# A change to a kernel

A Trainium2 kernel in Tile for eight cores. Each change is traced through the code before it is run; then its result is given, and at the end why.

## The inputs

From the reference program:

~~~python
D_MODEL = 1024
BATCH = 1
SEQ = 512
DEPTH = 1
DIFF_HEADS = 4
DIFF_HD = 64
DIFF_VD = 2 * DIFF_HD
DIFF_W = DIFF_HEADS * DIFF_VD
NSA_HEADS = 8
NSA_KV = 2
NSA_GQ = NSA_HEADS // NSA_KV
NSA_HD = 64
NSA_W = NSA_HEADS * NSA_HD
MIX_W = DIFF_W + NSA_W
CMP_LEN = 32
CMP_STRIDE = 16
CMP_HIDDEN = 256
SLC_BLOCK = 64
SLC_TOPK = 16
WINDOW = 512
Q_BLOCK = 128
SLC_Q_CHUNK = 64
N_BUCKETS = 32
MAX_DISTANCE = 128
N_BIAS_HEADS = DIFF_HEADS + NSA_HEADS
D_FF = -(-8 * D_MODEL // (3 * 256)) * 256
NSA_KV_W = NSA_KV * NSA_HD
N_IN = 3 * DIFF_HEADS * 2 * DIFF_HD + NSA_W + 6 * NSA_KV_W + 3 * NSA_HEADS
NEG = -1e30
EPS = 1e-6
kernel_name = "hymba_diff_nsa_block"
_drawn_inputs = setup_float32
def setup_float32(seed: int = 0) -> dict:
    key = jax.random.key(0)
    ks = jax.random.split(key, 24)
    f32 = jnp.float32
    nrm = lambda k, shape, s: (jax.random.normal(k, shape, f32) * s)
    gain = lambda k, shape: 1.0 + 0.05 * jax.random.normal(k, shape, f32)
    L = DEPTH
    return {
        "x": jax.random.normal(ks[0], (BATCH, SEQ, D_MODEL), f32),
        "norm1": gain(ks[1], (L, D_MODEL)),
        "w_in": nrm(ks[2], (L, D_MODEL, N_IN), D_MODEL ** -0.5),
        "lambda_q1": nrm(ks[3], (L, DIFF_HD), 0.1),
        "lambda_k1": nrm(ks[4], (L, DIFF_HD), 0.1),
        "lambda_q2": nrm(ks[5], (L, DIFF_HD), 0.1),
        "lambda_k2": nrm(ks[6], (L, DIFF_HD), 0.1),
        "diff_subln": gain(ks[7], (L, DIFF_VD)),
        "cmp_pos_k": nrm(ks[8], (L, CMP_LEN, NSA_HD), 0.5),
        "cmp_w1_k": nrm(ks[9], (L, CMP_LEN * NSA_HD, CMP_HIDDEN), (CMP_LEN * NSA_HD) ** -0.5),
        "cmp_w2_k": nrm(ks[10], (L, CMP_HIDDEN, NSA_HD), CMP_HIDDEN ** -0.5),
        "cmp_pos_v": nrm(ks[11], (L, CMP_LEN, NSA_HD), 0.5),
        "cmp_w1_v": nrm(ks[12], (L, CMP_LEN * NSA_HD, CMP_HIDDEN), (CMP_LEN * NSA_HD) ** -0.5),
        "cmp_w2_v": nrm(ks[13], (L, CMP_HIDDEN, NSA_HD), CMP_HIDDEN ** -0.5),
        "nsa_norm": gain(ks[14], (L, NSA_W)),
        "w_out": nrm(ks[15], (L, MIX_W, D_MODEL), MIX_W ** -0.5),
        "norm2": gain(ks[16], (L, D_MODEL)),
        "w_gate": nrm(ks[17], (L, D_MODEL, D_FF), D_MODEL ** -0.5),
        "w_up": nrm(ks[18], (L, D_MODEL, D_FF), D_MODEL ** -0.5),
        "w_down": nrm(ks[19], (L, D_FF, D_MODEL), D_FF ** -0.5),
        "rel_bias": nrm(ks[20], (N_BUCKETS, N_BIAS_HEADS), 0.5),
        "final_norm": gain(ks[21], (D_MODEL,)),
    }
def setup_float32(seed=0):
    import zlib
    import numpy as np
    out = dict(_drawn_inputs(seed))
    spreads = {}
    factors = {'lambda_q1': 4.361, 'lambda_k1': 3.167, 'lambda_q2': 8.0}
    for name, (base, spread) in spreads.items():
        noise = np.random.default_rng([zlib.crc32(name.encode()), seed]).standard_normal(out[name].shape)
        drawn = base * np.exp(spread * noise) if base else spread * noise
        out[name] = __import__('jax').numpy.asarray(drawn.astype(out[name].dtype))
    for name, factor in factors.items():
        out[name] = (out[name] * factor).astype(out[name].dtype)
    return out
def setup_inputs():
    return {k: jnp.asarray(v).astype(jnp.bfloat16) for k, v in setup_float32(0).items()}
~~~

## The kernel

This version passes the check below.

~~~python
import math
from contextlib import ExitStack
import ml_dtypes
import numpy as np
import concourse.bass as bass
from concourse.masks import make_identity
from concourse import mybir
AF = mybir.ActivationFunctionType
ALU = mybir.AluOpType
AX = mybir.AxisListType
BF = mybir.dt.bfloat16
F32 = mybir.dt.float32
C8 = ("core_a", "core_b", "hbm")
RG = [list(range(8))]
NEG = -1e30
EPS = 1e-6
def input_shard_spec():
    return {
        "cmp_w1_k": (None, None, C8),
        "cmp_w1_v": (None, None, C8),
        "w_gate": (None, None, C8),
        "w_up": (None, None, C8),
        "w_down": (None, C8, None),
    }
def _bucket(d):
    if d < 16:
        return d
    return min(31, 16 + int(math.log(d / 16) / math.log(8) * 16))
def _tables():
    eye = np.eye(128, dtype=np.float32)
    anti = eye[::-1].copy()
    t = np.arange(512).reshape(4, 128).T
    n = np.arange(32)
    ok = (n[None, None, :] * 16 + 31 <= t[:, :, None]) & (n < 31)
    cmask = np.where(ok, 0.0, NEG).astype(np.float32)
    has = (t >= 31).astype(np.float32)
    hot = np.zeros((128, 384), np.float32)
    for m in range(383):
        d = 255 - m
        if d < 0:
            hot[32, m] = NEG
        else:
            hot[_bucket(d), m] += 1.0
            hot[31, m] -= 1.0
    sel = np.zeros((128, 2, 32), np.float32)
    for p in range(128):
        for b in range(2):
            sel[p, b, b * 16 + p % 16] = 1.0
    selx = np.zeros((128, 2, 2, 32), np.float32)
    for hf in range(2):
        for bp in range(2):
            for m in range(32):
                selx[hf * 64 + bp * 32 + m, bp, hf, m] = 1.0
    cst = np.concatenate([anti, sel.reshape(128, 64), selx.reshape(128, 128), cmask.reshape(128, 128), has], axis=1)
    per = np.zeros((8, 128, 68), np.float32)
    for c in range(8):
        g = c // 4
        for d in range(64):
            per[c, g * 64 + d, d] = 1.0
        per[c, g * 64:(g + 1) * 64, 64] = 0.125
        per[c, :, 65] = 1.0 - (c % 2)
        per[c, :, 66] = -float(c % 2)
    i = np.arange(128)
    pair = np.concatenate([
        (i[:, None] % 64 == i[None, :64]),
        (i[:, None] % 32 == i[None, :] % 32),
        (i[:, None] % 64 == i[None, :] % 64) & (i[:, None] < 64),
        (i[:, None] % 64 == i[None, :] % 64),
    ], axis=1).astype(np.float32)
    b = ml_dtypes.bfloat16
    return hot[:33].astype(b), cst.astype(b), per.astype(b), pair
def kernel(tc, ins, outs):
    nc = tc.nc
    out = outs[0]
    hot_np, cst_np, per_np, pair_np = _tables()
    hot_d = nc.inline_tensor(hot_np, name="c_hot")
    cst_d = nc.inline_tensor(cst_np, name="c_cst")
    per_d = nc.inline_tensor(per_np, name="c_per")
    pair_d = nc.inline_tensor(pair_np, name="c_pair")
    PE, DVE, ACT, POOL, SP = nc.tensor, nc.vector, nc.scalar, nc.gpsimd, nc.sync
    with ExitStack() as es:
        sb = es.enter_context(tc.sbuf_pool(name="sb", bufs=1))
        wk = es.enter_context(tc.sbuf_pool(name="wk", bufs=3))
        pmm = es.enter_context(tc.psum_pool(name="pmm", bufs=4))
        ptp = es.enter_context(tc.psum_pool(name="ptp", bufs=2))
        po = es.enter_context(tc.psum_pool(name="po", bufs=2))
        dp = es.enter_context(tc.tile_pool(name="dr", bufs=1, space=bass.MemoryType.DRAM))
        kvT = sb.tile([128, 6, 512], BF, name="kvT")
        gall = sb.tile([64, 8, 64], BF, name="gall")
        dall = sb.tile([64, 8, 128], BF, name="dall")
        nall = sb.tile([64, 8, 64], BF, name="nall")
        hall = [sb.tile([128, 8, 4, 64], BF, name=f"hall{i}") for i in range(2)]
        rball = sb.tile([128, 8, 64], F32, name="rball")
        dr = [sb.tile([128, 2, 1024], BF, name=f"drr{z}") for z in range(2)]
        yall = [sb.tile([128, 2, 1024], BF, name=f"yall{z}") for z in range(2)]
        shared = [kvT, gall, dall, nall, hall[0], hall[1], rball, dr[0], dr[1], yall[0], yall[1]]
        ces = ExitStack()
        cc = ces.enter_context(tc.collective(replica_groups=RG, shared_outs=[t[:] for t in shared], sems=len(shared)))
        sem_of = {id(t): cc.sems[i] for i, t in enumerate(shared)}
        total = {}
        def send(dst_tile, dst, src, done=True, **kw):
            key = id(dst_tile)
            inc = cc.remote_dma_broadcast_einops(dst, src, remote_sem=sem_of[key], **kw)
            total[key] = total.get(key, 0) + inc
            if done:
                cc.wait_inc(sem_of[key], total[key], acquire=[dst_tile[:]])
        es.enter_context(tc.manual_schedule())
        xt = sb.tile([128, 4, 1024], BF, name="xt")
        xv = ins["x"][0].rearrange("(b p) d -> p b d", p=128)
        grow = sb.tile([8, 128], BF, name="grow")
        hot = sb.tile([33, 384], BF, name="hot_t")
        tab = sb.tile([33, 2], BF, name="tab")
        DVE.memset(tab[:], 1.0)
        ident = sb.tile([128, 128], BF, name="ident")
        make_identity(nc, ident[:])
        nhalf = sb.tile([128, 64], F32, name="nhalf")
        DVE.memset(nhalf[:], -0.5)
        def filler(n, src, cols):
            scr = ptp.tile([128, 512], F32, name="tp")
            for _ in range(n):
                PE.matmul(scr[:, 0:cols], lhsT=ident[:], rhs=src[:, 0:cols], start=True, stop=True)
        ppid = POOL.partition_id()
        POOL.dma_start(out=tab[0:32, 0:1], in_=ins["rel_bias"][:, bass.ds(ppid + 4, 1)])
        POOL.dma_start(out=tab[0:32, 1:2], in_=ins["rel_bias"][:, bass.ds(ppid // 2, 1)])
        identf = sb.tile([128, 128], F32, name="identf")
        make_identity(nc, identf[:])
        lamv = sb.tile([64, 4], BF, name="lamv")
        for i, nm in enumerate(["lambda_q1", "lambda_k1", "lambda_q2", "lambda_k2"]):
            POOL.dma_start(out=lamv[:, i:i + 1], in_=ins[nm][0].rearrange("(p o) -> p o", o=1))
        SP.dma_start(out=xt[:, 0], in_=xv[:, 0])
        SP.dma_start(out=grow[:], in_=ins["norm1"][0].rearrange("(j p) -> j p", p=128))
        SP.dma_start(out=xt[:, 1], in_=xv[:, 1])
        SP.dma_start(out=hot[:], in_=hot_d[:, :])
        SP.dma_start(out=xt[:, 2], in_=xv[:, 2])
        SP.dma_start(out=xt[:, 3], in_=xv[:, 3])
        pid = SP.partition_id()
        w3 = ins["w_in"][0].rearrange("(a p) d -> p a d", p=128)
        wA = sb.tile([128, 8, 6, 16], BF, name="wA")
        srcA = w3[:, :, 2048:2816].rearrange("p a (u s) -> p a u s", u=6)[:, :, :, bass.ds(pid * 16, 16)]
        for u in range(6):
            SP.dma_start(out=wA[:, :, u], in_=srcA[:, :, u])
        wB = sb.tile([128, 8, 128], BF, name="wB")
        SP.dma_start(out=wB[:, :, 0:64], in_=w3[:, :, bass.ds(pid * 64, 64)])
        SP.dma_start(out=wB[:, :, 64:128], in_=w3[:, :, bass.ds(pid * 64 + 512, 64)])
        fs = sb.tile([2, 384], BF, name="fs")
        fd = dp.tile([2, 384], BF, name="fd")
        wV = sb.tile([128, 8, 131], BF, name="wV")
        wC = sb.tile([128, 8, 64], BF, name="wC")
        per = sb.tile([128, 68], BF, name="per")
        cst = sb.tile([128, 452], BF, name="cst")
        anti = cst[:, 0:128]
        sel = cst[:, 128:192].rearrange("p (b m) -> p b m", b=2)
        selx = cst[:, 192:320].rearrange("p (b h m) -> p b h m", b=2, h=2)
        cmask = cst[:, 320:448].rearrange("p (b n) -> p b n", b=4)
        hascmp = cst[:, 448:452]
        selg = per[:, 0:64]
        def rsqrt(dst, ss, n, scale, cols):
            tmp = wk.tile([128, 8], F32, name="rs_tmp")
            DVE.tensor_scalar(tmp[0:n, 0:cols], ss, scale, EPS, op0=ALU.mult, op1=ALU.add)
            POOL.tensor_tensor(dst, tmp[0:n, 0:cols], nhalf[0:n, 0:cols], op=ALU.pow)
        hT = sb.tile([128, 8, 512], BF, name="hT")
        ss1 = sb.tile([128, 4], F32, name="ss1")
        rs1 = sb.tile([128, 4], F32, name="rs1")
        g1f = sb.tile([128, 8], F32, name="g1f")
        tps = [[pmm.tile([128, 4, 256], BF, name="mm") for _ in range(2)] for _ in range(2)]
        filler(10, ident, 128)
        for b in range(4):
            for j in range(8):
                PE.transpose(tps[b // 2][j // 4][:, j % 4, (b % 2) * 128:(b % 2) * 128 + 128],
                             xt[:, b, j * 128:(j + 1) * 128], ident[:])
            if b == 0:
                pgn = ptp.tile([128, 8], BF, name="tp")
                PE.transpose(pgn[:], grow[:], ident[0:8, 0:8])
                DVE.tensor_copy(g1f[:], pgn[:])
            if b == 1:
                filler(1, xt[:, 0], 512)
            junk = wk.tile([128, 1024], BF, name="junk")
            ACT.activation(junk[:], xt[:, b], AF.Square, accum_out=ss1[:, b:b + 1])
            if b % 2:
                for j in range(8):
                    DVE.tensor_scalar(hT[:, j, (b // 2) * 256:(b // 2) * 256 + 256], tps[b // 2][j // 4][:, j % 4],
                                      g1f[:, j:j + 1], None, op0=ALU.mult)
                    if j == 1:
                        rsqrt(rs1[:, b - 1:b + 1], ss1[:, b - 1:b + 1], 128, 1.0 / 1024, 2)
        pos = sb.tile([32, 2, 64], BF, name="pos")
        POOL.dma_start(out=pos[:, 0, :], in_=ins["cmp_pos_k"][0])
        POOL.dma_start(out=pos[:, 1, :], in_=ins["cmp_pos_v"][0])
        grow2 = sb.tile([13, 128], BF, name="grow2")
        gains = sb.tile([128, 13], F32, name="gains")
        POOL.dma_start(out=grow2[0:8], in_=ins["norm2"][0].rearrange("(j p) -> j p", p=128))
        POOL.dma_start(out=grow2[8:12], in_=ins["nsa_norm"][0].rearrange("(j p) -> j p", p=128))
        POOL.dma_start(out=grow2[12:13], in_=ins["diff_subln"][0:1, :])
        w2 = sb.tile([64, 8, 64], BF, name="w2")
        POOL.dma_start(out=w2[0:32], in_=ins["cmp_w2_k"][0].rearrange("(r p) d -> p r d", p=32))
        POOL.dma_start(out=w2[32:64], in_=ins["cmp_w2_v"][0].rearrange("(r p) d -> p r d", p=32))
        pF = ptp.tile([2, 384], F32, name="tp")
        PE.matmul(pF[:], lhsT=tab[:], rhs=hot[:], start=True, stop=True)
        ACT.copy(fs[:], pF[:])
        SP.dma_start(out=fd[:], in_=fs[:])
        SP.dma_start(out=wV[:, :, 0:128], in_=w3[:, :, bass.ds((pid // 2) * 128 + 1024, 128)])
        SP.dma_start(out=wV[:, :, 128:131], in_=w3[:, :, bass.ds(pid * 3 + 2816, 3)])
        SP.dma_start(out=wC[:], in_=w3[:, :, bass.ds(pid * 64 + 1536, 64)])
        SP.dma_start(out=per[:], in_=per_d[bass.ds(pid, 1), :, :].rearrange("o p c -> (o p) c"))
        SP.dma_start(out=cst[:], in_=cst_d[:, :])
        T3 = sb.tile([128, 2, 256], BF, name="T3")
        fa = fd[:]
        for i in (1, 0):
            SP.dma_start(out=T3[:, i, :],
                         in_=bass.AP(tensor=fa.tensor, offset=fa.offset + i * 384, ap=[[1, 128], [1, 256]]))
        w1 = sb.tile([128, 2, 16, 32], BF, name="w1")
        wo = sb.tile([128, 8, 1024], BF, name="wo")
        wos = ins["w_out"][0].rearrange("(j p) d -> p j d", p=128)
        wg = sb.tile([128, 8, 352], BF, name="wg")
        wgs = ins["w_gate"][0].rearrange("(j p) d -> p j d", p=128)
        wu = sb.tile([128, 8, 352], BF, name="wu")
        wus = ins["w_up"][0].rearrange("(j p) d -> p j d", p=128)
        wd = sb.tile([128, 3, 1024], BF, name="wd")
        wds = ins["w_down"][0, 0:256].rearrange("(k p) d -> p k d", p=128)
        xo = sb.tile([128, 512], BF, name="xo")
        pairm = sb.tile([128, 448], F32, name="pairm")
        gf = sb.tile([128, 256], BF, name="gf")
        big = [(wo[:, 2 * z:2 * z + 2], wos[:, 2 * z:2 * z + 2]) for z in range(4)]
        for z in range(2):
            big.append((wg[:, 4 * z:4 * z + 4], wgs[:, 4 * z:4 * z + 4]))
            big.append((wu[:, 4 * z:4 * z + 4], wus[:, 4 * z:4 * z + 4]))
        big += [(wd[:, 0], wds[:, 0]), (wd[:, 1], wds[:, 1]), (wd[0:96, 2], ins["w_down"][0, 256:352])]
        def prefetch(n=1):
            for _ in range(n):
                dst, src = big.pop(0)
                ix = (slice(0, 1),) + (0,) * (len(dst.shape) - 2) + (slice(0, 1),)
                DVE.memset(dst[ix], 0.0)
                SP.dma_start(out=dst, in_=src)
        def early_big(n):
            for _ in range(n):
                dst, src = big.pop(0)
                SP.dma_start(out=dst, in_=src)
        def late_small():
            xs = ins["x"][0].rearrange("(b s p) (h c) -> s h b p c", b=4, p=16, h=2)
            for h in range(2):
                SP.dma_start(out=xo[64 * h:64 * h + 64], in_=xs[bass.ds(pid, 1), h])
            SP.dma_start(out=pairm[:], in_=pair_d[:, :])
            for q in range(4):
                SP.dma_start(
                    out=gf[32 * q:32 * q + 32],
                    in_=ins["final_norm"][q * 256:(q + 1) * 256].rearrange("(o c) -> o c", o=1).to_broadcast([32, 256]),
                )
        perf = sb.tile([128, 4], F32, name="perf")
        filler(2, xt[:, 1], 512)
        pRB = ptp.tile([128, 512], F32, name="tp")
        for b in range(4):
            PE.matmul(pRB[:, b * 128:(b + 1) * 128], lhsT=rs1[:, b:b + 1].to_broadcast([128, 128]),
                      rhs=identf[:], start=True, stop=True)
        RB = sb.tile([128, 512], F32, name="RB")
        ACT.copy(RB[:], pRB[:])
        pA = pmm.tile([128, 512], F32, name="mm")
        for j in range(8):
            PE.matmul(pA[0:96], lhsT=wA[:, j].rearrange("p u s -> p (u s)"), rhs=hT[:, j, :],
                      start=(j == 0), stop=(j == 7))
        kvm = sb.tile([96, 512], BF, name="kvm")
        DVE.tensor_mul(kvm[:], pA[0:96], RB[0:96])
        send(kvT, kvT[:], kvm[:], repeat="R (u p) c -> S (R p) u c", sizes={"p": 16})
        DVE.memset(w1[0:1, 0, 0, 0:1], 0.0)
        SP.dma_start(out=w1[:, 0], in_=ins["cmp_w1_k"][0].rearrange("(j p) d -> p j d", p=128))
        SP.dma_start(out=w1[:, 1], in_=ins["cmp_w1_v"][0].rearrange("(j p) d -> p j d", p=128))
        early_big(4)
        pB = pmm.tile([128, 512], F32, name="mm")
        for j in range(8):
            PE.matmul(pB[:], lhsT=wB[:, j, :], rhs=hT[:, j, :], start=(j == 0), stop=(j == 7))
        dqT = sb.tile([64, 512], BF, name="dqT")
        dkT = sb.tile([64, 512], BF, name="dkT")
        DVE.scalar_tensor_tensor(dqT[:], pB[0:64], 0.125, RB[0:64], op0=ALU.mult, op1=ALU.mult)
        DVE.tensor_mul(dkT[:], pB[64:128], RB[64:128])
        lj = sb.tile([64, 2], F32, name="lj")
        ones = sb.tile([64, 128], F32, name="ones")
        POOL.memset(ones[:], 1.0)
        ls = sb.tile([128, 4], F32, name="ls")
        coef = ls[:, 3:4]
        def lam_a():
            DVE.tensor_mul(lj[:], lamv[:, 0::2], lamv[:, 1::2])
            pl = ptp.tile([128, 2], F32, name="tp")
            PE.matmul(pl[:], lhsT=ones[:], rhs=lj[:], start=True, stop=True)
            ACT.activation(ls[:, 0:2], pl[:], AF.Exp)
        def lam_b():
            DVE.tensor_sub(ls[:, 2:3], ls[:, 0:1], ls[:, 1:2])
            DVE.tensor_scalar(ls[:, 2:3], ls[:, 2:3], 0.2, perf[:, 2:3], op0=ALU.add, op1=ALU.mult)
            DVE.tensor_add(ls[:, 3:4], ls[:, 2:3], perf[:, 1:2])
        gdf = sb.tile([128, 8], F32, name="gdf")
        vaug = sb.tile([128, 4, 129], BF, name="vaug")
        gates = sb.tile([128, 4, 3], F32, name="gates")
        DVE.memset(vaug[:, :, 128:129], 1.0)
        vn = sb.tile([128, 2, 4, 65], BF, name="vn")
        DVE.memset(vn[:, :, :, 64:65], 1.0)
        kcp = sb.tile([128, 2, 2, 272], BF, name="kcp")
        DVE.memset(kcp[:, :, :, 256:272], 0.0)
        def projV(z):
            pV = pmm.tile([128, 2, 131], F32, name="mm")
            for i in range(2):
                b = 2 * z + i
                for j in range(8):
                    PE.matmul(pV[:, i, :], lhsT=hT[:, j, b * 128:(b + 1) * 128], rhs=wV[:, j, :],
                              start=(j == 0), stop=(j == 7))
            for i in range(2):
                b = 2 * z + i
                ACT.activation(vaug[:, b, 0:128], pV[:, i, 0:128], AF.Copy, scale=rs1[:, b:b + 1])
                DVE.tensor_scalar(gates[:, b, :], pV[:, i, 128:131], rs1[:, b:b + 1], None, op0=ALU.mult)
            if z == 1:
                ACT.activation(gates[:], gates[:], AF.Tanh, scale=0.5)
        nqT = sb.tile([128, 512], BF, name="nqT")
        pCs = []
        gh = sb.tile([128, 4], F32, name="gh")
        def projC(part):
            if part == 0:
                pCs.append(pmm.tile([128, 512], F32, name="mm"))
            pC = pCs[0]
            for j in range(4 * part, 4 * part + 4):
                for z in range(2):
                    PE.matmul(pC[64 * z:64 * z + 64], lhsT=wC[:, j, :], rhs=hT[:, j, :], start=(j == 0), stop=(j == 7))
            if part == 1:
                DVE.scalar_tensor_tensor(nqT[:], pC[:], perf[:, 0:1], RB[:], op0=ALU.mult, op1=ALU.mult)
                DVE.tensor_scalar(gates[:], gates[:], 0.5, 0.5, op0=ALU.mult, op1=ALU.add)
                POOL.tensor_mul(gh[:], gates[:, :, 0], hascmp)
        blocks = [("d", q) for q in range(4)] + [("s", q) for q in range(4)] + [("w", q) for q in (3, 2, 1, 0)]
        st = {}
        Od = [None, None]
        On = {}
        dout = sb.tile([128, 4, 128], BF, name="dout")
        acc = sb.tile([128, 4, 64], F32, name="acc")
        nout = sb.tile([128, 4, 64], BF, name="nout")
        def do_S(i):
            m, qi = blocks[i]
            qT, kT, ti = (dqT, dkT[:], 1) if m == "d" else (nqT, kvT[:, 2 if m == "s" else 4, :], 0)
            kl = (qi + 1) * 128
            S = pmm.tile([128, 512], F32, name="mm")
            PE.matmul(S[:, 0:kl], lhsT=qT[:, qi * 128:kl], rhs=kT[:, 0:kl], start=True, stop=False)
            lo = max(0, qi - 1) * 128
            w = kl - lo
            PE.matmul(S[:, lo:kl], lhsT=anti, rhs=T3[:, ti, 256 - w:256], start=False, stop=True)
            nm = wk.tile([128, 1], F32, name="nm")
            DVE.tensor_reduce(out=nm[:], in_=S[:, 0:kl], axis=AX.X, op=ALU.max, negate=True)
            st[i] = (S, nm)
        def do_exp(i):
            m, qi = blocks[i]
            kl = (qi + 1) * 128
            S, nm = st[i]
            P = wk.tile([128, 512], BF, name="P")
            ACT.activation(P[:, 0:kl], S[:, 0:kl], AF.Exp, bias=nm[:])
            st[i] = P
        def do_T(i):
            m, qi = blocks[i]
            kl = (qi + 1) * 128
            P = st[i]
            tp = ptp.tile([128, 512], BF, name="tp")
            for kj in range(qi + 1):
                PE.transpose(tp[:, kj * 128:(kj + 1) * 128], P[:, kj * 128:(kj + 1) * 128], ident[:])
            PT = wk.tile([128, 512], BF, name="PT")
            if qi == 3 or i == len(blocks) - 1:
                DVE.tensor_copy(PT[:, 0:kl], tp[:, 0:kl])
            else:
                ACT.copy(PT[:, 0:kl], tp[:, 0:kl])
            st[i] = PT
        def do_PV(i):
            m, qi = blocks[i]
            PT = st.pop(i)
            if m == "d":
                if qi % 2 == 0:
                    Od[qi // 2] = po.tile([128, 2, 129], F32, name="O")
                O, V, vw = Od[qi // 2][:, qi % 2, :], vaug, 129
            else:
                if m == "w" and qi == 0:
                    m = "w0"
                if m not in On:
                    On[m] = po.tile([128, 4, 65], F32, name="O")
                O, V, vw = On[m][:, qi, :], vn[:, 0 if m == "s" else 1], 65
            for kj in range(qi + 1):
                PE.matmul(O, lhsT=PT[:, kj * 128:(kj + 1) * 128], rhs=V[:, kj, 0:vw],
                          start=(kj == 0), stop=(kj == qi))
            if m == "s" and qi == 3:
                rc = wk.tile([128, 4], F32, name="rc4")
                DVE.reciprocal(rc[:], On["s"][:, :, 64])
                DVE.tensor_mul(rc[:], rc[:], gates[:, :, 1])
                DVE.tensor_mul(acc[:], On["s"][:, :, 0:64], rc[:].unsqueeze(2).to_broadcast([128, 4, 64]))
        def win_out(qs):
            O = On["w0" if qs[0] == 0 else "w"]
            lo, hi = qs[0], qs[-1] + 1
            rc = wk.tile([128, 4], F32, name="rcw")
            DVE.reciprocal(rc[:, lo:hi], O[:, lo:hi, 64])
            DVE.tensor_mul(rc[:, lo:hi], rc[:, lo:hi], gates[:, lo:hi, 2])
            for qi in qs:
                DVE.scalar_tensor_tensor(nout[:, qi, :], O[:, qi, 0:64], rc[:, qi:qi + 1], acc[:, qi, :],
                                         op0=ALU.mult, op1=ALU.add)
        gm = sb.tile([64, 64], BF, name="gm")
        cxs = {}
        def comp_copies():
            pp_ = ptp.tile([64, 2, 32], F32, name="tp")
            for i in range(2):
                PE.matmul(pp_[:, i, :], lhsT=pos[:, i, :], rhs=ident[0:32, 0:32], start=True, stop=True)
            ppv = pp_[:].rearrange("p i (j r) -> p i j r", r=2)
            for par in range(2):
                DVE.tensor_copy(kcp[par * 64:par * 64 + 64, :, 0, 256:272], ppv[:, :, :, par])
            n = 0
            for i in range(2):
                for g in range(2):
                    kv2 = kvT[g * 64:g * 64 + 64, i, :].rearrange("p (u r) -> p u r", r=2)
                    for par in range(2):
                        dst = kcp[par * 64:par * 64 + 64, i, g, 0:256]
                        if par == g:
                            POOL.tensor_copy(dst, kv2[:, :, par])
                        else:
                            DVE.tensor_copy(dst, kv2[:, :, par])
        def comp_mm():
            cps = po.tile([64, 2, 33], F32, name="O")
            for j in range(16):
                for i in range(2):
                    PE.matmul(cps[32 * i:32 * i + 32], lhsT=w1[:, i, j, :],
                              rhs=kcp[:, i, :, j:j + 257:8], start=(j == 0), stop=(j == 15))
            cb = sb.tile([64, 1], F32, name="cb")
            DVE.tensor_copy(cb[:], cps[:, 0, 32:33])
            cx = sb.tile([64, 2, 32], F32, name="cx")
            DVE.tensor_scalar(cx[:], cps[:, :, 0:32], cb[:], None, op0=ALU.add)
            cy = sb.tile([64, 2, 32], F32, name="cy")
            POOL.tensor_mul(cy[:], cx[:], cx[:])
            POOL.tensor_scalar(cy[:], cy[:], 0.044715, 1.0, op0=ALU.mult, op1=ALU.add)
            POOL.tensor_mul(cy[:], cy[:], cx[:])
            cxs["x"], cxs["y"] = cx, cy
        def comp_gelu():
            cx, cy = cxs["x"], cxs["y"]
            ACT.activation(cy[:], cy[:], AF.Tanh, scale=0.7978845608028654)
            POOL.tensor_scalar(cy[:], cy[:], 0.5, 0.5, op0=ALU.mult, op1=ALU.add)
            POOL.tensor_mul(gm[:], cy[:].rearrange("p g n -> p (g n)"), cx[:].rearrange("p g n -> p (g n)"))
            send(gall, gall[:], gm[:], repeat="R p f -> S p R f")
        def send_d():
            rc = wk.tile([128, 4], F32, name="rc")
            for z in range(2):
                DVE.reciprocal(rc[:, 2 * z:2 * z + 2], Od[z][:, :, 128])
            DVE.tensor_scalar(rc[:], rc[:], coef, None, op0=ALU.mult)
            for z in range(2):
                DVE.tensor_mul(dout[:, 2 * z:2 * z + 2, :], Od[z][:, :, 0:128],
                               rc[:, 2 * z:2 * z + 2].unsqueeze(2).to_broadcast([128, 2, 128]))
            send(dall, dall[:], dout[:], rearrange="R (S p) b c -> S (b p) R c", sizes={"p": 16})
        def make_vn():
            pv = pmm.tile([128, 2, 4, 64], F32, name="mm")
            for i, u in enumerate((3, 5)):
                for b in range(4):
                    PE.matmul(pv[:, i, b, :], lhsT=kvT[:, u, b * 128:(b + 1) * 128], rhs=selg, start=True, stop=True)
            ACT.copy(vn[:, :, :, 0:64], pv[:])
        kvc = sb.tile([128, 2, 32], BF, name="kvc")
        vc = sb.tile([32, 64], BF, name="vc")
        Pc = sb.tile([128, 4, 32], BF, name="Pc")
        rcc = sb.tile([128, 4], F32, name="rcc")
        def cmp_a():
            for i in range(2):
                pk = pmm.tile([128, 32], F32, name="mm")
                for g in range(2):
                    for r in range(8):
                        PE.matmul(pk[64 * g:64 * g + 64], lhsT=w2[32 * i:32 * i + 32, r, :],
                                  rhs=gall[32 * i:32 * i + 32, r, 32 * g:32 * g + 32],
                                  start=(r == 0), stop=(r == 7))
                DVE.tensor_copy(kvc[:, i, :], pk[:])
        def cmp_b():
            Sc = pmm.tile([128, 192], F32, name="mm")
            for b in range(4):
                PE.matmul(Sc[:, b * 32:b * 32 + 32], lhsT=nqT[:, b * 128:(b + 1) * 128], rhs=kvc[:, 0, :],
                          start=True, stop=True)
            PE.matmul(Sc[0:32, 128:192], lhsT=kvc[:, 1, :], rhs=selg, start=True, stop=True)
            sc = sb.tile([128, 4, 32], F32, name="sc")
            DVE.tensor_add(sc[:], Sc[:, 0:128].rearrange("p (b n) -> p b n", b=4), cmask)
            DVE.tensor_copy(vc[:], Sc[0:32, 128:192])
            mc = sb.tile([128, 4], F32, name="mc")
            DVE.tensor_reduce(out=mc[:], in_=sc[:], axis=AX.X, op=ALU.max)
            DVE.tensor_sub(sc[:], sc[:], mc[:].unsqueeze(2).to_broadcast([128, 4, 32]))
            cxs["sc"] = sc
        def cmp_c():
            ACT.activation(Pc[:], cxs["sc"][:], AF.Exp)
            DVE.tensor_reduce(out=rcc[:], in_=Pc[:], axis=AX.X, op=ALU.add)
            DVE.reciprocal(rcc[:], rcc[:])
            DVE.tensor_mul(rcc[:], rcc[:], gh[:])
        def cmp_d():
            tpc = pmm.tile([32, 512], BF, name="mm")
            for b in range(4):
                PE.transpose(tpc[:, b * 128:(b + 1) * 128], Pc[:, b, :], ident[:])
            PcT = sb.tile([32, 512], BF, name="PcT")
            ACT.copy(PcT[:], tpc[:])
            cxs["PcT"] = PcT
        def cmp_e():
            PcT = cxs["PcT"]
            Oc = po.tile([128, 4, 64], F32, name="O")
            for b in range(4):
                PE.matmul(Oc[:, b, :], lhsT=PcT[:, b * 128:(b + 1) * 128], rhs=vc[:], start=True, stop=True)
            tcm = sb.tile([128, 4, 64], F32, name="tcm")
            DVE.tensor_mul(tcm[:], Oc[:], rcc[:].unsqueeze(2).to_broadcast([128, 4, 64]))
            DVE.tensor_add(acc[:], acc[:], tcm[:])
        oT = sb.tile([128, 8, 64], BF, name="oT")
        def mix_T(z, src):
            tpo = ptp.tile([128, 4, 64], BF, name="tp")
            for j in range(4):
                PE.transpose(tpo[:, j, :], src[:, j * 128:(j + 1) * 128], ident[0:64, 0:64])
            DVE.tensor_mul(oT[:, 4 * z:4 * z + 4, :], tpo[:],
                           gdf[:, 4 * z:4 * z + 4].unsqueeze(2).to_broadcast([128, 4, 64]))
        def mix_mm(z, px, c0, cw):
            for j in range(4 * z, 4 * z + 4):
                for hh in range(2):
                    PE.matmul(px[64 * hh:64 * hh + 64], lhsT=oT[:, j, :],
                              rhs=wo[:, j, hh * 512 + c0:hh * 512 + c0 + cw],
                              start=(j == 4 * z), stop=(j == 4 * z + 3))
        xd = sb.tile([128, 512], F32, name="xd")
        mix = sb.tile([64, 512], BF, name="mix")
        od = sb.tile([64, 4, 128], F32, name="od")
        def diff_a():
            POOL.tensor_add(od[:], dall[:, 0::2, :], dall[:, 1::2, :])
        def diff_b():
            ssd = sb.tile([64, 4], F32, name="ssd")
            jd = sb.tile([64, 128], F32, name="jd")
            for h in range(4):
                ACT.activation(jd[:], od[:, h], AF.Square, accum_out=ssd[:, h:h + 1])
            rsd = sb.tile([64, 4], F32, name="rsd")
            rsqrt(rsd[:], ssd[:], 64, 1.0 / 128, 4)
            POOL.tensor_mul(mix[:].rearrange("p (h v) -> p h v", h=4), od[:],
                            rsd[:].unsqueeze(2).to_broadcast([64, 4, 128]))
        def diff_c():
            mix_T(0, mix[:])
        pxd = []
        def diff_d():
            pxd.append(pmm.tile([128, 512], F32, name="mm"))
            mix_mm(0, pxd[0], 0, 512)
        projV(0)
        lam_a()
        pgn2 = ptp.tile([128, 13], BF, name="tp")
        PE.transpose(pgn2[:], grow2[:], ident[0:13, 0:13])
        DVE.tensor_copy(gains[:], pgn2[:])
        DVE.tensor_scalar(gdf[:, 0:4], gains[:, 12:13].to_broadcast([128, 4]), 0.8, None, op0=ALU.mult)
        DVE.tensor_copy(gdf[:, 4:8], gains[:, 8:12])
        DVE.tensor_copy(perf[:], per[:, 64:68])
        lam_b()
        do_S(0)
        do_S(1)
        do_exp(0)
        projV(1)
        comp_copies()
        after = {
            0: [lambda: projC(0), prefetch],
            1: [lambda: projC(1), comp_mm, prefetch],
            2: [make_vn, comp_gelu, late_small],
            3: [prefetch],
            4: [send_d, prefetch],
            5: [cmp_a],
            6: [cmp_b, diff_a, prefetch],
            7: [cmp_c, diff_b, prefetch],
            8: [cmp_d, prefetch],
            9: [cmp_e],
            10: [diff_c],
            11: [],
        }
        nb = len(blocks)
        for i in range(nb + 1):
            if i + 2 < nb:
                do_S(i + 2)
            if i + 1 < nb:
                do_exp(i + 1)
            if i < nb:
                do_T(i)
            if i >= 1:
                do_PV(i - 1)
            if i == nb - 1:
                win_out((1, 2, 3))
            for f in after.get(i, []):
                f()
        win_out((0,))
        send(nall, nall[:], nout[:], rearrange="R (S p) b c -> S (b p) R c", sizes={"p": 16})
        diff_d()
        DVE.tensor_add(xd[:], pxd[0][:], xo[:])
        filler(1, wo[:, 0], 384)
        ssn = sb.tile([64, 1], F32, name="ssn")
        jn = sb.tile([64, 512], F32, name="jn")
        nv = nall[:].rearrange("p r c -> p (r c)")
        mix_T(1, nv)
        ACT.activation(jn[:], nv, AF.Square, accum_out=ssn[:])
        pdup = po.tile([128, 1], F32, name="O")
        rsn = sb.tile([128, 1], F32, name="rsn")
        x2b = sb.tile([128, 512], BF, name="x2b")
        g2v = gains[:, 0:8].rearrange("p (a j) -> p j a", a=2)
        h2T = [sb.tile([128, 2, 2, 64], BF, name=f"h2T{i}") for i in range(2)]
        rb2 = sb.tile([128, 64], F32, name="rb2")
        PE.matmul(pdup[:], lhsT=pairm[0:64, 192:320], rhs=ssn[:], start=True, stop=True)
        rsqrt(rsn[:], pdup[:], 128, 1.0 / 512, 1)
        pxn = [pmm.tile([128, 256], F32, name="mm") for _ in range(2)]
        for i in range(2):
            mix_mm(1, pxn[i], 256 * i, 256)
        for i in range(2):
            cs = slice(256 * i, 256 * i + 256)
            DVE.scalar_tensor_tensor(x2b[:, cs], pxn[i][:], rsn[:], xd[:, cs], op0=ALU.mult, op1=ALU.add)
            tph = ptp.tile([128, 2, 2, 64], BF, name="tp")
            for j in range(2):
                PE.transpose(tph[:, j].rearrange("p a r -> p (a r)"),
                             x2b[:, i * 256 + j * 128:i * 256 + j * 128 + 128], ident[:])
            DVE.tensor_mul(h2T[i][:], tph[:], g2v[:, 2 * i:2 * i + 2].unsqueeze(3).to_broadcast([128, 2, 2, 64]))
            send(hall[i], hall[i][:].rearrange("p r k c -> p r (k c)"), h2T[i][:].rearrange("p j a c -> p (j a c)"),
                 repeat="R p f -> S p R f")
            if i == 0:
                filler(1, wo[:, 0], 256)
        ssr = sb.tile([128, 1], F32, name="ssr")
        jr = sb.tile([128, 512], F32, name="jr")
        ACT.activation(jr[:], x2b[:], AF.Square, accum_out=ssr[:])
        filler(1, wo[:, 0], 512)
        pq = po.tile([128, 1], F32, name="O")
        PE.matmul(pq[:], lhsT=pairm[:, 320:448], rhs=ssr[:], start=True, stop=True)
        rr2 = sb.tile([128, 1], F32, name="rr2")
        rsqrt(rr2[:], pq[:], 128, 1.0 / 1024, 1)
        filler(2, wo[:, 0], 512)
        pr = po.tile([128, 64], F32, name="O")
        PE.matmul(pr[:], lhsT=rr2[0:64].to_broadcast([64, 128]), rhs=pairm[0:64, 0:64], start=True, stop=True)
        DVE.tensor_copy(rb2[:], pr[:])
        send(rball, rball[:], rb2[:], repeat="R p f -> S p R f")
        RB2 = sb.tile([128, 512], F32, name="RB2")
        DVE.tensor_copy(RB2[:].rearrange("p (b r q) -> p b r q", b=4, r=8),
                        rball[:].rearrange("p r (b q) -> p b r q", b=4))
        ffT = sb.tile([128, 3, 512], BF, name="ffT")
        MW = (128, 128, 96)
        def ffn_mm(pt, w, m, half):
            for k in range(4):
                c = (k % 2) * 4 + 2 * half + k // 2
                PE.matmul(pt[0:MW[m]], lhsT=w[:, c, m * 128:m * 128 + MW[m]],
                          rhs=hall[half][:, :, k, :].rearrange("p r (b q) -> p b r q", b=4),
                          start=(half == 0 and k == 0), stop=(half == 1 and k == 3))
        for m in range(3):
            mw = MW[m]
            pool, nm = (pmm, "mm") if m < 2 else (po, "O")
            pg = pool.tile([128, 512], F32, name=nm)
            pu = pool.tile([128, 512], F32, name=nm)
            gs = wk.tile([128, 512], F32, name="gs")
            sg = wk.tile([128, 512], F32, name="sg")
            s2 = wk.tile([128, 512], F32, name="s2")
            if m == 0:
                for half in range(2):
                    ffn_mm(pg, wg, m, half)
                    ffn_mm(pu, wu, m, half)
            else:
                for half in range(2):
                    ffn_mm(pg, wg, m, half)
            DVE.tensor_mul(gs[0:mw], pg[0:mw], RB2[0:mw])
            ACT.activation(sg[0:mw], gs[0:mw], AF.Silu)
            DVE.tensor_mul(s2[0:mw], sg[0:mw], RB2[0:mw])
            if m > 0:
                for half in range(2):
                    ffn_mm(pu, wu, m, half)
            DVE.tensor_mul(ffT[0:mw, m, :], s2[0:mw], pu[0:mw])
        dn = [sb.tile([128, 2, 1024], BF, name=f"dn{z}") for z in range(2)]
        y = [sb.tile([128, 256], BF, name=f"y{z}") for z in range(2)]
        ov = out[0].rearrange("(b p) d -> p b d", p=128)
        def down(z):
            pds = [(i, hh, pmm.tile([128, 512], F32, name="mm")) for i in range(2) for hh in range(2)]
            for ks in (((0, 1), (2,)) if z == 0 else ((0, 1, 2),)):
                for (i, hh, pd) in pds:
                    b = 2 * z + i
                    for k in ks:
                        kw = MW[k]
                        PE.matmul(pd[:], lhsT=ffT[0:kw, k, b * 128:(b + 1) * 128],
                                  rhs=wd[0:kw, k, hh * 512:(hh + 1) * 512], start=(k == 0), stop=(k == 2))
            for (i, hh, pd) in pds:
                if hh == 0:
                    DVE.tensor_copy(dn[z][:, i, 0:512], pd[:])
                else:
                    ACT.copy(dn[z][:, i, 512:1024], pd[:])
                    send(dr[z], dr[z][:, i], dn[z][:, i], done=(i == 1),
                         rearrange="R (S p) c -> S (R p) c", sizes={"p": 16})
        def final(z):
            py = po.tile([128, 256], F32, name="O")
            for q in range(4):
                o = py[32 * q:32 * q + 32]
                PE.matmul(o, lhsT=selx[:, z, q // 2, :], rhs=x2b[:, (q % 2) * 256:(q % 2) * 256 + 256],
                          start=True, stop=False)
                for i in range(2):
                    PE.matmul(o, lhsT=sel[:, i, :], rhs=dr[z][:, i, q * 256:(q + 1) * 256],
                              start=False, stop=(i == 1))
            ss3 = sb.tile([128, 1], F32, name=f"ss3{z}")
            j3 = sb.tile([128, 256], F32, name=f"j3{z}")
            ACT.activation(j3[:], py[:], AF.Square, accum_out=ss3[:])
            p3 = ptp.tile([128, 1], F32, name="tp")
            PE.matmul(p3[:], lhsT=pairm[:, 64:192], rhs=ss3[:], start=True, stop=True)
            rr3 = sb.tile([128, 1], F32, name=f"rr3{z}")
            rsqrt(rr3[:], p3[:], 128, 1.0 / 1024, 1)
            DVE.scalar_tensor_tensor(y[z][:], py[:], rr3[:], gf[:], op0=ALU.mult, op1=ALU.mult)
            for q in range(4):
                send(yall[z], yall[z][:, :, q * 256:(q + 1) * 256], y[z][32 * q:32 * q + 32], done=(q == 3),
                     repeat="R (b p) f -> S (R p) b f", sizes={"p": 16})
        down(0)
        down(1)
        final(0)
        final(1)
        ces.close()
        for z in range(2):
            SP.dma_start(out=ov[:, 2 * z:2 * z + 2], in_=yall[z][:])
~~~

## The check

Each version is built for the chip and then run in the instruction-level simulator with its race detector on. The run must end, and the outputs must be finite and agree with the reference within bounds. A version can fail by a data race, a semaphore race, a deadlock, NaN or inf, wrong values, a read of memory that it has not written, or a refusal by the build. The simulator fills memory that was never written with NaN and refuses most reads of bytes that still belong to an earlier tile. Tile gives a tile its slot at its first write; tiles of one tag take their slots in the order in which the code first writes them, while other ready work may be reordered; a deadlock over slots is found when the kernel is built.

## Change 1, to the kernel above

~~~diff
--- before.py
+++ after.py
@@ -3,6 +3,7 @@
 import ml_dtypes
 import numpy as np
 import concourse.bass as bass
+from concourse.libnrt import PhysicalAddress, get_dma_mask_from_physical, logical_to_physical_core_id
 from concourse.masks import make_identity
 from concourse import mybir
 AF = mybir.ActivationFunctionType
@@ -92,7 +93,7 @@
         hall = [sb.tile([128, 8, 4, 64], BF, name=f"hall{i}") for i in range(2)]
         rball = sb.tile([128, 8, 64], F32, name="rball")
         dr = [sb.tile([128, 2, 1024], BF, name=f"drr{z}") for z in range(2)]
-        yall = [sb.tile([128, 2, 1024], BF, name=f"yall{z}") for z in range(2)]
+        yall = [dp.tile([2, 128, 1024], BF, name=f"yall{z}") for z in range(2)]
         shared = [kvT, gall, dall, nall, hall[0], hall[1], rball, dr[0], dr[1], yall[0], yall[1]]
         ces = ExitStack()
         cc = ces.enter_context(tc.collective(replica_groups=RG, shared_outs=[t[:] for t in shared], sems=len(shared)))
@@ -679,13 +680,23 @@
             rr3 = sb.tile([128, 1], F32, name=f"rr3{z}")
             rsqrt(rr3[:], p3[:], 128, 1.0 / 1024, 1)
             DVE.scalar_tensor_tensor(y[z][:], py[:], rr3[:], gf[:], op0=ALU.mult, op1=ALU.mult)
-            for q in range(4):
-                send(yall[z], yall[z][:, :, q * 256:(q + 1) * 256], y[z][32 * q:32 * q + 32], done=(q == 3),
-                     repeat="R (b p) f -> S (R p) b f", sizes={"p": 16})
+            POOL_E, SP_E = mybir.EngineType.Pool, mybir.EngineType.SP
+            for arm in tc.SwitchCoreId([POOL_E, SP_E], n=128):
+                rank = arm.logical % 8
+                def phys(r):
+                    return logical_to_physical_core_id(arm.logical - rank + r, arm.node_id_4)
+                to = phys(0)
+                pa = PhysicalAddress.from_phys(to, node_id=arm.node_id_4)
+                cc.remote_dma(
+                    yall[z][:, rank * 16:rank * 16 + 16, :].rearrange("b p (q c) -> q b p c", q=4), y[z][:],
+                    remote_sem=sem_of[id(yall[z])], pid=pa.pnc, routing_id=pa.rid,
+                    dma_engine_mask=get_dma_mask_from_physical(phys(rank), to))
+                if rank == 0:
+                    arrivals = sum(bin(get_dma_mask_from_physical(phys(r), to)).count("1") for r in range(8))
+                    cc.wait_inc(sem_of[id(yall[z])], arrivals, acquire=[yall[z][:]])
+                    SP.dma_start(out=out[0, 256 * z:256 * z + 256], in_=yall[z][:].rearrange("b p d -> (b p) d"))
         down(0)
         down(1)
         final(0)
         final(1)
         ces.close()
-        for z in range(2):
-            SP.dma_start(out=ov[:, 2 * z:2 * z + 2], in_=yall[z][:])
~~~

### Trace

1. The hunks, in order.
- Import hunk: adds `PhysicalAddress`, `get_dma_mask_from_physical` and `logical_to_physical_core_id`. No buffer is touched.
- Allocation hunk: `yall[0]` and `yall[1]` move from SBUF `[128, 2, 1024]` to the DRAM pool `dp` as `[2, 128, 1024]`. They stay in `shared`, so each keeps its own semaphore.
- `final` hunk: four broadcasts per `z` are replaced by one `cc.remote_dma` per core to rank 0, inside `tc.SwitchCoreId`. Rank 0 alone waits and copies to `out`.
- Tail hunk: the copy from `yall` to `ov` after `ces.close()` is removed. `ov` stays defined and unused.

2. Space and memory kind. Two SBUF tiles of 2*1024*2 = 4096 bytes per partition each are removed, so SBUF shrinks. Each DRAM tile is 2*128*1024*2 = 524288 bytes. `yall0` and `yall1` are separate tiles in `dp`, beside `fd`. No compute engine names `yall` now: its writer is the remote DMA and its reader is `SP.dma_start`. Both may address HBM. The space question closes.

3. Do source and destination enumerate the same elements? `y[z]` is `[128, 256]`. In `final`, `o = py[32 * q:32 * q + 32]` puts quarter q on partitions 32q..32q+31. Within it, `sel[p, b, b * 16 + p % 16] = 1.0` and `selx` use rows b*16+p. Thus source partition = 32q + 16b + p.
- Destination: `yall[z][:, rank * 16:rank * 16 + 16, :]` is `[2, 16, 1024]`. After `"b p (q c) -> q b p c", q=4` it is `[4, 2, 16, 256]`. Its flat row is q*32 + b*16 + p.
- First row, 0: q=0, b=0, p=0. A middle row, 53: q=1, b=1, p=5, to columns 256..511 of row 16*rank+5 in block 1. The last row, 127: q=3, b=1, p=15, columns 768..1023.
- Both sides hold 32768 elements in the same order. The ranks of the two patterns differ (2 and 4 dims). Whether `cc.remote_dma` insists on equal shapes is not decided by any printed line. The SBUF side takes partitions from dim 0 only, as required; only the DRAM side has extra dims.

4. Does the final copy restore the token order? The old path put row R*16+p, block b, at token (2z+b)*128 + R*16+p through `ov`. The new path flattens `"b p d -> (b p) d"` into `out[0, 256 * z:256 * z + 256]`, so block b, row r becomes token 256z + 128b + r.
- For z=0, b=0, rank 0, p=0: token 0 on both paths.
- For z=1, b=0, rank 3, p=7: 256 + 55 = 311 on both.
- For z=1, b=1, rank 7, p=15: 256 + 128 + 127 = 511 on both.
Eight ranks of 16 rows cover 128 rows with no overlap, so the copy reads no unwritten bytes once all eight have landed.

5. Are the writes ordered before the read? Rank 0 computes `arrivals` as the sum of set bits over the eight sender masks, its own included, and calls `cc.wait_inc(..., arrivals, acquire=[yall[z][:]])`. The Trainium skill's DMA page says each participating engine's last descriptor is a strongly ordered +1, landing only after that engine's data. If the remote form posts one increment per masked engine, eight masks of n bits give 8n, and only the full sum satisfies the wait. For example, 16-bit masks would give 128, while seven completed senders plus 15 engines give 127. The mask passed to each DMA and the mask counted use the same function with the same rank and `to`.
   The body of `cc.remote_dma`, including any padding of the increment, is not printed. The call supplies exactly the mask that the count uses, and no printed constant contradicts it.

6. Can another stream feed the semaphore? Index 9 of `cc.sems` serves `yall[0]` and index 10 serves `yall[1]`. The old sends on them are gone, and `send` no longer uses these keys. Each semaphore has one round of eight contributions and one wait. On ranks 1..7 nothing arrives and nothing waits. The missing wait therefore leaves no local semaphore half consumed.

7. Is the source ready and safe? `DVE.scalar_tensor_tensor(y[z][:], ...)` writes all 128 partitions before the switch. Each core takes one arm and reads the local `y[z]`, a dependency seen through the tile. `y0` and `y1` are separate tiles, each written once, so the second pass cannot overwrite an in-flight read. The column slices of the old loop are gone but the whole tile is now one source, so nothing is left unsent.

8. Could rank 0 hold up the others? Suppose its arm for z=0 waits on Pool or SP until all eight cores deliver. Each core's delivery needs `dr[0]`, sent in `down(0)`, and each core issues `down(1)` before `final(0)`. Rank 0 has therefore queued its own `dr[0]` and `dr[1]` sends before entering the arm, and also issues its own `yall[0]` contribution before waiting. Ranks 1..7 need nothing from rank 0 after that. For z=1, Pool's `rsqrt` on rank 0 may start late, but no other core waits for it except to complete arrivals at rank 0. There is no cycle.

9. Do the addresses name the right core? `arm.logical - rank` is the first core of an aligned group of eight. For logical 13, rank is 5 and `phys(0)` maps logical 8. For logical 127, rank is 7 and the base is 120. `n=128` covers 16 chips of eight cores. `pid=pa.pnc` and `routing_id=pa.rid` come from that target. Whether a DRAM tile in `shared_outs` resolves to the peer's HBM copy lies in the builder and is not printed.

10. Neighbours and the close. The old output copies followed `ces.close()`; the new one sits in the rank-0 arm after the acquire. Its input is local HBM and its destination is `out`, and the two copies hit disjoint rows 0..255 and 256..511. The old queue's waits on SBUF `yall` leave with the removed blocks. The HBM read follows a completed semaphore rather than mere issue order, which heeds the DMA page's warning that one DMA does not order another.

11. Who writes `out` on ranks 1..7? Nobody: `SP.dma_start` to `out` stands under `if rank == 0:`. Formerly every core wrote a full copy. If the check reads every core's copy, seven would be unwritten and NaN. `input_shard_spec` speaks only of inputs, and no printed line says which core's output is compared. This remains open. It is the most plausible way to fail, but it is not shown by the kernel's code.

12. Weighing. Layout, coverage, semaphore count and progress all close on the code. The riskiest new access is the rank-0 read of DRAM `yall[z]`, covered by `cc.wait_inc(..., arrivals, acquire=[yall[z][:]])`. Residual doubts are the unwritten outputs on seven cores (NaN), then acceptance of a DRAM shared target by the builder. Neither is established, so the forecast leans to a pass.

Verdict before the run: it passes the check (chance of passing: 60 in 100).

### Result

The version passed the check.

## Why change 1 passed

A near version produced NaN or inf:

~~~text
concourse.bass_interp.WorkerFailure: Worker process crashed during simulation: 1 (exit code 1), 4 (exit code 1), 5 (exit code 1), 6 (exit code 1), 8 (exit code 1)
Worker 1 raised bass_rust.NonfiniteError: yall0_120 has 229376 nan elements, 87.5%
(The other workers' errors are in this exception's `raised`, and on stderr.)
~~~

From that version to this one:

~~~diff
--- before.py
+++ after.py
@@ -681,14 +681,19 @@
             rsqrt(rr3[:], p3[:], 128, 1.0 / 1024, 1)
             DVE.scalar_tensor_tensor(y[z][:], py[:], rr3[:], gf[:], op0=ALU.mult, op1=ALU.mult)
-            for arm in tc.SwitchCoreId([mybir.EngineType.Pool], n=128):
+            POOL_E, SP_E = mybir.EngineType.Pool, mybir.EngineType.SP
+            for arm in tc.SwitchCoreId([POOL_E, SP_E], n=128):
                 rank = arm.logical % 8
-                to = logical_to_physical_core_id(arm.logical - rank, arm.node_id_4)
+                def phys(r):
+                    return logical_to_physical_core_id(arm.logical - rank + r, arm.node_id_4)
+                to = phys(0)
                 pa = PhysicalAddress.from_phys(to, node_id=arm.node_id_4)
                 cc.remote_dma(
                     yall[z][:, rank * 16:rank * 16 + 16, :].rearrange("b p (q c) -> q b p c", q=4), y[z][:],
                     remote_sem=sem_of[id(yall[z])], pid=pa.pnc, routing_id=pa.rid,
-                    dma_engine_mask=get_dma_mask_from_physical(int(arm) % 128, to))
+                    dma_engine_mask=get_dma_mask_from_physical(phys(rank), to))
                 if rank == 0:
-                    cc.wait_inc(sem_of[id(yall[z])], 16, acquire=[yall[z][:]])
+                    arrivals = sum(bin(get_dma_mask_from_physical(phys(r), to)).count("1") for r in range(8))
+                    cc.wait_inc(sem_of[id(yall[z])], arrivals, acquire=[yall[z][:]])
+                    SP.dma_start(out=out[0, 256 * z:256 * z + 256], in_=yall[z][:].rearrange("b p d -> (b p) d"))
         down(0)
         down(1)
@@ -696,4 +701,2 @@
         final(1)
         ces.close()
-        for z in range(2):
-            SP.dma_start(out=out[0, 256 * z:256 * z + 256], in_=yall[z][:].rearrange("b p d -> (b p) d"))
~~~

The place most open to breaking is rank 0's read of DRAM `yall[z]`, now filled by one remote DMA from each of eight cores, where before each core broadcast to every core. Two lines protect it.

First, `arrivals` sums the set bits of the eight senders' masks. `acquire=[yall[z][:]]` then makes the later `SP.dma_start` wait for that total. `cc.wait_inc` itself holds no engine here; this core's later accesses to the acquired buffer wait. The DMA page gives the rule: each engine posts its +1 after its own data, so only the full count shows that every slice landed.

Second, the copy stands under `if rank == 0:`. On the other seven cores nothing writes `yall[z]`, and nothing there reads it.

The near version had neither. It announced 16 and copied on every core after `ces.close()`. The message gives 229376 NaN elements, 87.5%. One `yall` holds 2·128·1024 = 262144 elements, and seven eighths of that is 229376: the part present is exactly the size of one sender's share. That fits rank 0 reading once 16 increments had come, likely one sender's. A core other than rank 0 would have shown 100%. The message does not print which core is worker 1. The other workers' errors are not printed; likely they are the unwritten copies on other ranks. The effect of the old mask argument `int(arm) % 128` alone is not run.

On a chip. No chip run of this version is shown, and a pass in the simulator leaves that open.

The trace in hindsight. Step 6 is wrong that nothing waits on ranks 1 to 7: the join after the arms pads their counts up to rank 0's total, and the end of the kernel waits for every announced count. Its conclusion, that no semaphore is left half consumed, holds. Step 5 decided it, on the full count over eight masks, together with step 10, which placed the copy in the rank-0 arm after the acquire. Step 5 rested on the unprinted body of `cc.remote_dma`, and the pass supports its assumption of one increment per masked engine. Step 8 supposed that the arm might wait on Pool or SP; the announcement itself holds neither, and only the copy, which SP issues, waits. The result settles step 11's doubt: the check does not need `out` written on ranks 1 to 7. It also settles step 3's doubt about the 2-dim and 4-dim patterns, and step 9's about a DRAM tile as a shared target, as far as the simulator and build go.

To carry over. When a broadcast becomes a gather to one core, check that the announced count sums every sender's engine mask, and that only the receiving core reads the gathered buffer.
